# A change to a kernel

A Trainium2 kernel in Tile for eight cores. Each change is traced through the code before it is run; then its result is given, and at the end why.

## The inputs

From the reference program:

~~~python
D_MODEL = 1024
BATCH = 1
SEQ = 256
DEPTH = 1
RNN_WIDTH = 512
RNN_BLOCKS = 8
RNN_BLOCK = RNN_WIDTH // RNN_BLOCKS
RNN_CONV = 4
RG_C = 8.0
NSA_HEADS = 8
NSA_KV_HEADS = 2
HEAD_DIM = 64
NSA_GROUP = NSA_HEADS // NSA_KV_HEADS
NSA_WIDTH = NSA_HEADS * HEAD_DIM
KV_WIDTH = NSA_KV_HEADS * HEAD_DIM
N_NSA_BRANCHES = 3
CMP_LEN = 32
CMP_STRIDE = 16
CMP_HIDDEN = 128
SEL_LEN = 64
SEL_TOPK = 16
WINDOW = 512
Q_BLOCK = 128
SC_WIDTH = 512
SC_CONV = 3
N_MIXERS = 3
N_GROUPS = 4
EXPERTS_PER_GROUP = 8
N_EXPERTS = N_GROUPS * EXPERTS_PER_GROUP
EXPERT_HIDDEN = 256
TOPK_IN_GROUP = 2
IN_SPLITS = (RNN_WIDTH, RNN_WIDTH, NSA_WIDTH) + (KV_WIDTH,) * 6 + (NSA_HEADS * N_NSA_BRANCHES,) + (SC_WIDTH,) * 3 + (N_MIXERS * D_MODEL,)
IN_WIDTH = sum(IN_SPLITS)
RMS_EPS = 1e-6
NEG_INF = -1e30
FORCE_SCORE = 1e6
kernel_name = 'hybrid_rglru_nsa_shortconv_hmoe'
~~~

The reference program's inputs, by name, type and shape, before any split over the cores:

~~~text
x: bfloat16 [1, 256, 1024]
mix_norm: bfloat16 [1, 1024]
w_in: bfloat16 [1, 1024, 6936]
rnn_conv_w: bfloat16 [1, 4, 512]
rnn_conv_b: bfloat16 [1, 512]
rg_wa: bfloat16 [1, 8, 64, 64]
rg_ba: bfloat16 [1, 8, 64]
rg_wx: bfloat16 [1, 8, 64, 64]
rg_bx: bfloat16 [1, 8, 64]
rg_lambda: bfloat16 [1, 512]
cmp_pe: bfloat16 [1, 2, 32, 64]
cmp_w1: bfloat16 [1, 2, 2048, 128]
cmp_b1: bfloat16 [1, 2, 128]
cmp_w2: bfloat16 [1, 2, 128, 64]
cmp_b2: bfloat16 [1, 2, 64]
q_norm: bfloat16 [1, 64]
k_norm: bfloat16 [1, 3, 64]
sc_conv_w: bfloat16 [1, 3, 512]
w_rnn_out: bfloat16 [1, 512, 1024]
w_nsa_out: bfloat16 [1, 512, 1024]
w_sc_out: bfloat16 [1, 512, 1024]
w_out: bfloat16 [1, 1024, 1024]
ffn_norm: bfloat16 [1, 1024]
router_group_w: bfloat16 [1, 1024, 4]
router_group_b: bfloat16 [1, 4]
router_expert_w: bfloat16 [1, 1024, 32]
router_expert_b: bfloat16 [1, 32]
exp_w_gate: bfloat16 [1, 32, 1024, 256]
exp_w_up: bfloat16 [1, 32, 1024, 256]
exp_w_down: bfloat16 [1, 32, 256, 1024]
~~~

## The kernel

This version passes the check below.

~~~python
from concourse import mybir, bass
from concourse.masks import make_identity
F = mybir.dt.float32
B = mybir.dt.bfloat16
ACT = mybir.ActivationFunctionType
ALU = mybir.AluOpType
AX = mybir.AxisListType
SH = ("core_a", "core_b", "hbm")
GROUP = [list(range(8))]
EPS = 1e-6
def input_shard_spec():
    return {
        "rnn_conv_w": (None, None, SH), "rnn_conv_b": (None, SH),
        "rg_wa": (None, SH, None, None), "rg_ba": (None, SH, None),
        "rg_wx": (None, SH, None, None), "rg_bx": (None, SH, None),
        "rg_lambda": (None, SH), "sc_conv_w": (None, None, SH),
        "w_rnn_out": (None, None, SH), "w_nsa_out": (None, None, SH),
        "w_sc_out": (None, None, SH), "w_out": (None, None, SH),
        "cmp_w1": (None, None, SH, None), "ffn_norm": (None, SH), "router_group_w": (None, SH, None),
        "router_expert_w": (None, SH, None),
        "exp_w_gate": (None, SH, None, None), "exp_w_up": (None, SH, None, None),
        "exp_w_down": (None, SH, None, None),
    }
def kernel(tc, ins, outs):
    nc = tc.nc
    V, S, G, T = nc.vector, nc.scalar, nc.gpsimd, nc.tensor
    out = outs[0]
    w_in = ins["w_in"][0]
    pid = nc.sync.partition_id()
    grp = pid // 4
    sync = mybir.DependencyInfo(mybir.DependencyClass.Sync, mybir.DependencyReason.DATA)
    def after(ins_, *others):
        for o in others:
            tc.add_manual_dep(ins_.ins, o.ins.name, sync, reason="queue depth")
    with tc.sbuf_pool(name="sb", bufs=1) as sb, tc.psum_pool(name="ps", bufs=8) as pp:
        ET = mybir.EngineType
        order = tc.manual_schedule(engines={ET.Activation, ET.SP, ET.PE, ET.DVE})
        order.__enter__()
        def tile(shape, dt, name):
            return sb.tile(shape, dt, name=name)
        def ps(name, dt=F):
            return pp.tile([128, 512 if dt == F else 1024], dt, name=name, tag="bank", uniquify=True)
        LNEXP, TANH, SQRT = "natural_log_exp_and_others", "exp_and_others", "sqrt_and_others"
        I32 = mybir.dt.int32
        DEPTH = 3.6
        chain = []
        def load(out_, in_, *deps, depth=DEPTH):
            d = nc.sync.dma_start(out=out_, in_=in_)
            esz = 1
            for n_ in out_.shape:
                esz *= n_
            run = out_.shape[-1] * 2
            cost = max(0.06, esz * 2 / (330e3 if run >= 512 else 180e3))
            tot = cost
            for prev, pcst in reversed(chain):
                tot += pcst
                if tot > depth:
                    after(d, prev)
                    break
            after(d, *deps)
            chain.append((d, cost))
            return d
        x_t = tile([128, 2, 1024], B, "x_t")
        for a in range(2):
            load(x_t[:, a], ins["x"][0, 128 * a:128 * a + 128])
        idb = tile([128, 128], B, "idb")
        with tc.high_priority():
            make_identity(nc, idb[:])
        oneb = tile([128, 128], B, "oneb")
        V.memset(oneb[:], 1.0)
        junkb = tile([128, 512], B, "junkb")
        V.memset(junkb[:], 0.0)
        onef = tile([128, 128], F, "onef")
        V.memset(onef[:], 1.0)
        blk = tile([128, 128], F, "blk")
        V.memset(blk[:], 0.0)
        V.memset(blk[0:64, 0:64], 1.0)
        V.memset(blk[64:128, 64:128], 1.0)
        mneg = tile([128, 128], B, "mneg")
        V.memset(mneg[:], 0.0)
        ups = tile([128, 128], B, "ups")
        V.memset(ups[:], 1.0)
        mc = tile([128, 2, 15], F, "mc")
        V.memset(mc[:], 0.0)
        anym = tile([128, 2], F, "anym")
        V.memset(anym[:], 1.0)
        epst = tile([128, 1], F, "epst")
        V.memset(epst[:], EPS)
        kc2 = tile([128, 2, 304], B, "kc2")
        V.memset(kc2[:, :, 288:304], 0.0)
        ci = tile([128, 259], B, "ci")
        V.memset(ci[:, 0:3], 0.0)
        pidv = nc.vector.partition_id()
        G.affine_select(out=mneg[:], in_=mneg[:], compare_op=ALU.is_ge, fill=-1e30, base=0, pattern=[[-1, 128]], channel_multiplier=1)
        G.affine_select(out=mc[:], in_=mc[:], compare_op=ALU.is_ge, fill=-1e30, base=-31, pattern=[[128, 2], [-16, 15]], channel_multiplier=1)
        G.affine_select(out=anym[:], in_=anym[:], compare_op=ALU.is_ge, fill=0.0, base=-31, pattern=[[128, 2]], channel_multiplier=1)
        G.affine_select(out=ups[:], in_=ups[:], compare_op=ALU.is_gt, fill=0.0, base=0, pattern=[[1, 128]], channel_multiplier=-1)
        PE2 = tile([64, 2, 64], B, "PE2")
        PR = tile([16, 128], B, "PR")
        V.memset(PR[:], 0.0)
        gcol = tile([128, 8], B, "gcol")
        S.dma_start(out=gcol[:], in_=ins["mix_norm"][0].rearrange("(p k) -> p k", p=128))
        S.dma_start(out=PE2[:], in_=ins["cmp_pe"][0].rearrange("a l d -> (a l) d").unsqueeze(1).to_broadcast([64, 2, 64]))
        S.preload_act_table_set(LNEXP)
        S.dma_start(out=PR[8:9, :].rearrange("r (b d) -> r b d", b=2), in_=ins["q_norm"][:, :].unsqueeze(1).to_broadcast([1, 2, 64]))
        S.dma_start(out=PR[9:10, :], in_=ins["k_norm"][0, 1:3].rearrange("(o a) d -> o (a d)", o=1))
        G.dma_start(out=PR[0:4, 0:64], in_=ins["rnn_conv_w"][0])
        G.dma_start(out=PR[1:4, 64:128], in_=ins["sc_conv_w"][0])
        G.dma_start(out=PR[4:5, 0:64], in_=ins["rnn_conv_b"][:, :])
        G.dma_start(out=PR[5:6, 0:64], in_=ins["rg_ba"][0])
        G.dma_start(out=PR[6:7, 0:64], in_=ins["rg_bx"][0])
        G.dma_start(out=PR[7:8, 0:64], in_=ins["rg_lambda"][:, :])
        G.dma_start(out=PR[10:11, 0:64], in_=ins["k_norm"][0, 0:1])
        G.dma_start(out=PR[11:13, 0:64], in_=ins["cmp_b2"][0])
        G.dma_start(out=PR[13:15, :], in_=ins["cmp_b1"][0])
        wab = tile([64, 2, 64], B, "wab")
        G.dma_start(out=wab[:, 0], in_=ins["rg_wa"][0, 0])
        G.dma_start(out=wab[:, 1], in_=ins["rg_wx"][0, 0])
        ioti = tile([128, 256], I32, "ioti")
        G.iota(ioti[:], pattern=[[1, 256]], base=1, channel_multiplier=0)
        wk = w_in.rearrange("(p k) c -> p k c", p=128)
        def load_cols(t, specs):
            for dst, off, n in specs:
                load(t[:, :, dst:dst + n], wk[:, :, off:off + n] if isinstance(off, int) else wk[:, :, bass.ds(off, n)])
        w_cv = tile([128, 8, 256], B, "w_cv")
        load_cols(w_cv, [(0, 1536, 256)])
        cw1 = tile([128, 2, 4, 128], B, "cw1")
        load(cw1[0:64], ins["cmp_w1"][0].rearrange("a (l d) f -> d a l f", d=64))
        w_qk = tile([128, 8, 192], B, "w_qk")
        load_cols(w_qk, [(0, pid * 64 + 1024, 64), (64, grp * 64 + 1792, 64), (128, grp * 64 + 2048, 64)])
        w_rs = tile([128, 8, 320], B, "w_rs")
        load_cols(w_rs, [(0, pid * 64, 64), (64, pid * 64 + 2840, 64), (128, pid * 64 + 512, 64), (192, pid * 64 + 3352, 64)])
        w_v = tile([128, 8, 131], B, "w_v")
        load_cols(w_v, [(0, grp * 64 + 1920, 64), (64, grp * 64 + 2176, 64), (128, pid * 3 + 2304, 3)])
        cw2 = tile([128, 2, 64], B, "cw2")
        b2r = tile([1, 64], B, "b2r")
        load_cols(w_rs, [(256, pid * 64 + 2328, 64)])
        w_mg = tile([128, 8, 384], B, "w_mg")
        load_cols(w_mg, [(128 * j, pid * 128 + 3864 + 1024 * j, 128) for j in range(3)])
        wo = tile([128, 8, 128], B, "wo")
        won = tile([64, 8, 128], B, "won")
        load(wo[0:64], ins["w_rnn_out"][0].rearrange("(p r) c -> p r c", p=64))
        load(wo[64:128], ins["w_sc_out"][0].rearrange("(p r) c -> p r c", p=64))
        load(won[:], ins["w_nsa_out"][0].rearrange("(p r) c -> p r c", p=64))
        wout = tile([128, 8, 128], B, "wout")
        load(wout[:], ins["w_out"][0].rearrange("(p r) c -> p r c", p=128))
        fg = tile([128, 1], B, "fg")
        fgb = tile([128, 128], B, "fgb")
        wr = tile([128, 36], B, "wr")
        rb = tile([128, 36], B, "rb")
        wg = [tile([128, 8, 256], B, f"wg{e}") for e in range(4)]
        wu = [tile([128, 8, 256], B, f"wu{e}") for e in range(4)]
        wd = [tile([128, 2, 1024], B, f"wd{e}") for e in range(4)]
        ew = []
        for e in range(4):
            for t, nme in ((wg, "exp_w_gate"), (wu, "exp_w_up")):
                src = ins[nme][0, e].rearrange("(k p) c -> p k c", p=128)
                for h in range(4):
                    ew.append((t[e][:, 2 * h:2 * h + 2], src[:, 2 * h:2 * h + 2]))
        for c in range(2):
            for e in range(4):
                src = ins["exp_w_down"][0, e].rearrange("(k p) c -> p k c", p=128)
                for f in range(2):
                    ew.append((wd[e][:, f:f + 1, 512 * c:512 * c + 512], src[:, f:f + 1, 512 * c:512 * c + 512]))
        def load_experts(n, *deps):
            for i in range(min(n, len(ew))):
                load(*ew.pop(0), *(deps if i == 0 else ()), depth=3.2)
        load_experts(12)
        idf = tile([128, 128], F, "idf")
        V.tensor_copy(idf[:], idb[:])
        gcf = tile([128, 8], F, "gcf")
        V.tensor_copy(gcf[:], gcol[:])
        def warm(n):
            w = ps("warm")
            for _ in range(n):
                T.matmul(w[:], lhsT=oneb[:], rhs=junkb[:], start=True, stop=True)
        warm(5)
        ss = tile([128, 2], F, "ss")
        junk = tile([128, 1024], B, "junk")
        junk2 = tile([128, 1024], B, "junk2")
        V.scalar_tensor_tensor(junk2[:], x_t[:, 0], 1.0, x_t[:, 0], ALU.mult, ALU.mult, accum_out=ss[:, 0:1])
        S.activation(junk[:], x_t[:, 1], ACT.Square, accum_out=ss[:, 1:2])
        xk = x_t[:].rearrange("p a (d k) -> p a k d", k=8)
        xps = [ps(f"xp{k}", B) for k in range(4)]
        for a in range(2):
            for k in range(8):
                c = (k % 2) * 256 + 128 * a
                T.transpose(xps[k // 2][:, c:c + 128], xk[:, a, k], idb[:])
        prpe = ps("prpe", B)
        T.transpose(prpe[:, 0:64], PE2[:].rearrange("r b d -> r (b d)"), idb[0:64, 0:64])
        warm(1)
        rst = tile([128, 2], F, "rst")
        S.activation(rst[:], ss[:], ACT.Ln, scale=1.0 / 1024, bias=epst[:])
        S.activation(rst[:], rst[:], ACT.Exp, scale=-0.5)
        xhi = [tile([128, 256], B, f"xhi{k}") for k in range(8)]
        xlo = [tile([128, 256], B, f"xlo{k}") for k in range(8)]
        def hi(k):
            c = (k % 2) * 256
            if k in (2, 3, 6, 7):
                V.tensor_scalar(xhi[k][:], xps[k // 2][:, c:c + 256], gcf[:, k:k + 1], None, ALU.mult)
            else:
                S.activation(xhi[k][:], xps[k // 2][:, c:c + 256], ACT.Copy, scale=gcf[:, k:k + 1])
        def lo(k):
            c = (k % 2) * 256
            V.scalar_tensor_tensor(xlo[k][:], xps[k // 2][:, c:c + 256], gcf[:, k:k + 1], xhi[k][:], ALU.mult, ALU.subtract)
        hi(3)
        V.tensor_copy(kc2[:, :, 256:288], prpe[:, 0:64].rearrange("p (a l) -> p a l", a=2))
        dg = tile([128, 2, 128], F, "dg")
        rbp = ps("rbp")
        for a in range(2):
            V.tensor_scalar(dg[:, a], idf[:], rst[:, a:a + 1], None, ALU.mult)
            T.matmul(rbp[:, 128 * a:128 * a + 128], lhsT=onef[:], rhs=dg[:, a], start=True, stop=True)
        for k in (0, 1, 2, 4, 5, 7, 6):
            hi(k)
        S.copy(cw1[64:128], cw1[0:64])
        KO = (3, 0, 2, 1, 4, 7, 5, 6)
        rbc = tile([128, 256], F, "rbc")
        V.tensor_copy(rbc[:], rbp[:, 0:256])
        eu = tile([128, 2], F, "eu")
        G.tensor_scalar(eu[:], ss[:], 64 * EPS / 1024, 64 * EPS * EPS, ALU.mult, ALU.add)
        dge = tile([128, 2, 128], B, "dge")
        for a in range(2):
            G.tensor_scalar(dge[:, a], idb[:], eu[:, a:a + 1], None, ALU.mult)
        def proj(p, cols, rhs=xhi, start=True, stop=True, rows=slice(0, 128)):
            for k in KO:
                T.matmul(p[rows, 0:256], lhsT=cols(k), rhs=rhs[k][:], start=start and k == KO[0], stop=stop and k == KO[7])
        pcs = [ps("pc0"), ps("pc1")]
        for j in range(2):
            proj(pcs[j], lambda k: w_cv[:, k, 128 * j:128 * j + 128])
        lo(3)
        V.tensor_tensor(kc2[:, 0, 0:256], pcs[0][:, 0:256], rbc[:], ALU.mult)
        lo(0)
        V.tensor_tensor(kc2[:, 1, 0:256], pcs[1][:, 0:256], rbc[:], ALU.mult)
        kcs = tile([128, 2, 4, 17], B, "kcs")
        for j in range(2):
            V.tensor_copy(kcs[:, j], kc2[:, j, bass.ds(pidv * 4, 272)].rearrange("p (c l) -> p l c", l=16)[:, 0:4, :])
        cpay = tile([128, 2, 2, 17], F, "cpay")
        pcg = [ps("pcg0"), ps("pcg1")]
        for j in range(2):
            for l in range(4):
                for g in range(2):
                    T.matmul(pcg[g][:, 17 * j:17 * j + 17], lhsT=cw1[64 * g:64 * g + 64, j, l], rhs=kcs[64 * g:64 * g + 64, j, l], start=l == 0, stop=l == 3)
        V.tensor_copy(cpay[:, 0].rearrange("p a b -> p (a b)"), pcg[0][:, 0:34])
        S.copy(cpay[:, 1].rearrange("p a b -> p (a b)"), pcg[1][:, 0:34])
        ca = tile([128, 8, 68], F, "ca")
        with tc.collective(replica_groups=GROUP, shared_outs=[ca[:]], sems=1) as cc:
            i0 = cc.remote_dma_broadcast_einops(ca[:], cpay[:].rearrange("p g a b -> p (g a b)"), remote_sem=cc.sems[0], repeat="R p f -> S p R f")
            cc.wait_inc(cc.sems[0], i0, acquire=[ca[:]])
        G.dma_start(out=cw2[:], in_=ins["cmp_w2"][0].rearrange("a f d -> f a d"))
        G.dma_start(out=b2r[:], in_=ins["cmp_b2"][0, 1:2])
        G.dma_start(out=fg[:], in_=ins["ffn_norm"][0].rearrange("(p k) -> p k", p=128))
        G.dma_start(out=fgb[:], in_=ins["ffn_norm"][0].partition_broadcast(128))
        G.dma_start(out=wr[:, 0:4], in_=ins["router_group_w"][0])
        G.dma_start(out=wr[:, 4:36], in_=ins["router_expert_w"][0])
        G.dma_start(out=rb[:, 0:4], in_=ins["router_group_b"][0].partition_broadcast(128))
        G.dma_start(out=rb[:, 4:36], in_=ins["router_expert_b"][0].partition_broadcast(128))
        lo(2)
        wqq = tile([128, 8, 2, 64], B, "wqq")
        V.tensor_copy(wqq[:], w_qk[:, :, 0:64].unsqueeze(2).to_broadcast([128, 8, 2, 64]))
        pq, pk_ = ps("pq"), ps("pk_")
        cq = lambda k: wqq[:, k].rearrange("p a b -> p (a b)")
        ck = lambda k: w_qk[:, k, 64:192]
        proj(pk_, ck, stop=False)
        prp = ps("prp", B)
        T.transpose(prp[:, 0:15], PR[0:15, :], idb[0:15, 0:15])
        PT = tile([128, 15], F, "PT")
        def pc(i, lo=0, hi=128):
            return PT[lo:hi, i:i + 1]
        for k in (1, 4, 7, 5, 6):
            lo(k)
        V.tensor_copy(PT[:], prp[:, 0:15])
        dtap = tile([128, 4, 128], B, "dtap")
        for i in range(4):
            G.tensor_scalar(dtap[:, i], idb[:], pc(i), None, ALU.mult)
        proj(pq, cq, stop=False)
        proj(pk_, ck, rhs=xlo, start=False)
        proj(pq, cq, rhs=xlo, start=False)
        p5 = ps("p5")
        sqq = tile([128, 256], F, "sqq")
        sqk = tile([128, 256], F, "sqk")
        rsq = tile([128, 256], F, "rsq")
        rsk = tile([128, 256], F, "rsk")
        qn = tile([128, 256], F, "qn")
        kn = tile([128, 256], F, "kn")
        ssp = [ps("ssq"), ps("ssk")]
        def sumsq(sp, sq):
            T.matmul(sp[:, 0:256], lhsT=blk[:], rhs=sq[:], start=True, stop=False, skip_group_check=True)
            for a in range(2):
                T.matmul(sp[:, 128 * a:128 * a + 128], lhsT=oneb[:], rhs=dge[:, a], start=False, stop=a == 1, skip_group_check=True)
        S.activation(sqk[:], pk_[:, 0:256], ACT.Square)
        S.activation(sqq[:], pq[:, 0:256], ACT.Square)
        sumsq(ssp[1], sqk)
        sumsq(ssp[0], sqq)
        proj(p5, lambda k: w_rs[:, k, 0:128])
        hid = tile([128, 2, 16], B, "hid")
        zz = tile([128, 34], F, "zz")
        bt = tile([128, 2], F, "bt")
        z = tile([128, 2, 15], F, "z")
        z2 = tile([128, 2, 15], F, "z2")
        zv = zz[:].rearrange("p (a c) -> p a c", a=2)
        V.tensor_reduce(zz[:], ca[:, :, bass.ds(pidv // 4 * 34, 34)].rearrange("p r c -> p c r"), axis=AX.X, op=ALU.add)
        lam = tile([64, 4], F, "lam")
        hb = tile([64, 2], F, "hb")
        nrst = tile([128, 2], F, "nrst")
        V.tensor_scalar(lam[:, 0:1], pc(7, 0, 64), -1.0, None, ALU.mult)
        V.tensor_tensor(bt[:], zv[:, :, 16], PT[:, 13:15], ALU.add)
        V.tensor_tensor(lam[:, 1:2], lam[:, 0:1], pc(7, 0, 64), ALU.min)
        V.tensor_tensor(z[:], zv[:, :, 0:15], bt[:].unsqueeze(2).to_broadcast([128, 2, 15]), ALU.add)
        V.tensor_scalar(hb[:], PT[0:64, 5:7], 0.5, None, ALU.mult)
        V.tensor_tensor(z2[:], z[:], z[:], ALU.mult)
        V.tensor_scalar(nrst[:], rst[:], -1.0, None, ALU.mult)
        V.tensor_scalar(z2[:], z2[:], 0.044715, 1.0, ALU.mult, ALU.add)
        V.tensor_tensor(z2[:], z2[:], z[:], ALU.mult)
        S.activation(z2[:], z2[:], ACT.Exp, scale=-2 * 0.7978845608028654)
        S.activation(rsk[:], ssp[1][:, 0:256], ACT.Ln, scale=1.0 / 64)
        S.activation(rsk[:], rsk[:], ACT.Exp, scale=-0.5)
        S.activation(rsq[:], ssp[0][:, 0:256], ACT.Ln, scale=1.0 / 64)
        S.activation(rsq[:], rsq[:], ACT.Exp, scale=-0.5)
        S.activation(lam[:, 1:2], lam[:, 1:2], ACT.Exp)
        S.activation(lam[:, 1:2], lam[:, 1:2], ACT.Ln, bias=1.0)
        V.tensor_scalar(z2[:], z2[:], 1.0, None, ALU.add)
        V.reciprocal(z2[:], z2[:])
        V.tensor_tensor(hid[:, :, 0:15], z2[:], z[:], ALU.mult)
        pk = ps("pk")
        T.matmul(pk[0:64, 0:15], lhsT=cw2[:, 0], rhs=hid[:, 0, 0:15], start=True, stop=True)
        T.matmul(pk[0:15, 64:128], lhsT=hid[:, 1, 0:15], rhs=cw2[:, 1], start=True, stop=False)
        T.matmul(pk[0:15, 64:128], lhsT=oneb[0:1, 0:15], rhs=b2r[:], start=False, stop=True)
        kcp = tile([64, 15], F, "kcp")
        ksq = tile([64, 15], F, "ksq")
        kcn = tile([64, 15], F, "kcn")
        vc = tile([15, 64], B, "vc")
        V.scalar_tensor_tensor(kn[:], pk_[:, 0:256], pc(9), rsk[:], ALU.mult, ALU.mult)
        V.scalar_tensor_tensor(qn[:], pq[:, 0:256], pc(8), rsq[:], ALU.mult, ALU.mult)
        V.tensor_scalar(kcp[:], pk[0:64, 0:15], pc(11, 0, 64), None, ALU.add)
        V.tensor_tensor(ksq[:], kcp[:], kcp[:], ALU.mult)
        V.tensor_scalar(kcn[:], kcp[:], pc(10, 0, 64), None, ALU.mult)
        V.tensor_copy(vc[:], pk[0:15, 64:128])
        V.tensor_tensor(ci[0:64, 3:259], p5[0:64, 0:256], rbc[0:64, :], ALU.mult)
        xown = tile([128, 2, 128], B, "xown")
        V.tensor_copy(xown[:], x_t[:, :, bass.ds(pidv * 128, 128)])
        V.scalar_tensor_tensor(lam[:, 2:3], lam[:, 0:1], 0.0, lam[:, 1:2], ALU.max, ALU.add)
        V.tensor_scalar(lam[:, 2:3], lam[:, 2:3], 4.0, None, ALU.mult)
        V.tensor_scalar(lam[:, 3:4], lam[:, 2:3], -1.0, None, ALU.mult)
        mx = tile([128, 2, 3], F, "mx")
        nm = tile([128, 2, 3], F, "nm")
        sm = tile([128, 2, 3], F, "sm")
        fac = tile([128, 2, 3], F, "fac")
        ge = tile([128, 2, 3], F, "ge")
        krs = tile([128, 15], F, "krs")
        sc, P = {}, {}
        sps = {1: ps("s1"), 2: ps("s2")}
        pk2 = ps("pk2")
        for a in range(2):
            for j, r in ((1, 0), (2, 64)):
                o = sps[j][:, 128 * a:128 * a + 128 * (a + 1)]
                T.matmul(o, lhsT=qn[r:r + 64, 128 * a:128 * a + 128], rhs=kn[r:r + 64, 0:128 * (a + 1)], start=True, stop=False)
                sc[j, a] = o
            for j in (1, 2):
                T.matmul(sps[j][:, 256 * a:256 * a + 128], lhsT=idb[:], rhs=mneg[:], start=False, stop=True)
            if a == 0:
                T.matmul(pk2[:, 0:15], lhsT=onef[0:64, :], rhs=ksq[:], start=True, stop=True)
                S.activation(krs[:], pk2[:, 0:15], ACT.Ln, scale=1.0 / 64, bias=epst[:])
                S.activation(krs[:], krs[:], ACT.Exp, scale=-0.5)
                S.preload_act_table_set(TANH)
        for a in range(2):
            T.matmul(pk2[:, 16 + 16 * a:16 * a + 31], lhsT=qn[0:64, 128 * a:128 * a + 128], rhs=kcn[:], start=True, stop=True)
        s0 = pk2[:, 16:48]
        pcv, p6 = ps("pcv"), ps("p6")
        for i in range(4):
            T.matmul(pcv[0:64, 0:256], lhsT=dtap[0:64, i, 0:64], rhs=ci[0:64, i:i + 256], start=i == 0, stop=i == 3)
        ub = tile([64, 256], B, "ub")
        pv = ps("pv")
        for a in range(2):
            for k in KO:
                T.matmul(pv[:, 256 * a:256 * a + 131], lhsT=xhi[k][:, 128 * a:128 * a + 128], rhs=w_v[:, k], start=k == KO[0], stop=k == KO[7])
        proj(p6, lambda k: w_rs[:, k, 128:256])
        pri = ps("pri")
        def rowmax(j):
            for a in range(2):
                V.reduce_max(mx[:, a, j:j + 1], sc[j, a], axis=AX.X)
            V.tensor_scalar(nm[:, :, j:j + 1], mx[:, :, j:j + 1], -0.125, None, ALU.mult)
        def expo(j):
            for a in range(2):
                n = 15 if j == 0 else 128 * (a + 1)
                P[j, a] = tile([128, n], B, f"P{j}{a}")
                S.activation(P[j, a][:], sc[j, a], ACT.Exp, scale=0.125, bias=nm[:, a, j:j + 1], accum_out=sm[:, a, j:j + 1])
        def gate(j):
            V.scalar_tensor_tensor(fac[:, :, j], ge[:, :, j], 1.0, sm[:, :, j], ALU.add, ALU.mult)
            V.reciprocal(fac[:, :, j], fac[:, :, j])
            if j == 0:
                V.tensor_tensor(fac[:, :, 0], fac[:, :, 0], anym[:], ALU.mult)
            for a in range(2):
                V.tensor_scalar(P[j, a][:], P[j, a][:], fac[:, a, j:j + 1], None, ALU.mult)
        vt = tile([128, 2, 128], B, "vt")
        rowmax(1)
        expo(1)
        scm = tile([128, 2, 15], F, "scm")
        rowmax(2)
        V.tensor_scalar(ub[:], pcv[0:64, 0:256], pc(4, 0, 64), None, ALU.add)
        for j in range(2):
            T.matmul(pri[0:64, 256 * j:256 * j + 256], lhsT=wab[:, j], rhs=ub[:], start=True, stop=True)
        expo(2)
        V.tensor_tensor(scm[:], s0.rearrange("p (a c) -> p a c", a=2)[:, :, 0:15], krs[:].unsqueeze(1).to_broadcast([128, 2, 15]), ALU.mult)
        V.tensor_tensor(scm[:], scm[:], mc[:], ALU.add)
        V.reduce_max(mx[:, :, 0], scm[:], axis=AX.X)
        V.tensor_scalar(nm[:, :, 0:1], mx[:, :, 0:1], -0.125, None, ALU.mult)
        for a in range(2):
            sc[0, a] = scm[:, a]
        for a in range(2):
            S.activation(ge[:, a], pv[:, 256 * a + 128:256 * a + 131], ACT.Exp, scale=nrst[:, a:a + 1])
        expo(0)
        for a in range(2):
            S.activation(vt[:, a], pv[:, 256 * a:256 * a + 128], ACT.Copy, scale=rst[:, a:a + 1])
        rysh = tile([128, 256], F, "rysh")
        shb = tile([128, 2, 256], F, "shb")
        gate(1)
        V.tensor_tensor(rysh[:], p6[:, 0:256], rbc[:], ALU.mult)
        gl = tile([64, 256], F, "gl")
        S.activation(gl[:], rysh[0:64, :], ACT.Square, scale=0.044715 ** 0.5)
        G.tensor_tensor(shb[64:128, 0], rysh[64:128, :], rbc[64:128, :], ALU.mult)
        Tr = tile([64, 2, 256], F, "Tr")
        for j in range(2):
            S.activation(Tr[:, j], pri[0:64, 256 * j:256 * j + 256], ACT.Tanh, scale=0.5, bias=hb[:, j:j + 1])
        aa_ = tile([64, 256], F, "aa_")
        S.activation(aa_[:], Tr[:, 0], ACT.Exp, scale=lam[:, 3:4], bias=lam[:, 3:4])
        st = tile([64, 256], F, "st")
        S.activation(st[:], Tr[:, 0], ACT.Tanh, scale=lam[:, 2:3], bias=lam[:, 2:3])
        ry = rysh[0:64, :]
        iu = tile([64, 256], F, "iu")
        G.tensor_scalar(iu[:], Tr[:, 1], 1.0, None, ALU.add)
        G.tensor_tensor(iu[:], iu[:], ub[:], ALU.mult)
        PTs = tile([128, 6, 128], B, "PTs")
        blocks = [(j, a, kb) for j in (1, 2) for a in range(2) for kb in range(a + 1)]
        ptps = {}
        def ptr(j):
            ptp = ptps[j] = ps(f"ptp{j}", B)
            for i, (jj, a, kb) in enumerate(blocks):
                if jj == j:
                    T.transpose(ptp[:, 128 * (i % 3):128 * (i % 3) + 128], P[j, a][:, 128 * kb:128 * kb + 128], idb[:])
            return lambda: V.tensor_copy(PTs[:, 3 * (j - 1):3 * j].rearrange("p a b -> p (a b)"), ptp[:, 0:384])
        m2 = tile([64, 256], F, "m2")
        pm = []
        def merge_gate(j):
            pm.append(ps(f"pm{j}"))
            proj(pm[j], lambda k: w_mg[:, k, 128 * j:128 * j + 128])
        c1 = ptr(1)
        p7 = ps("p7")
        proj(p7, lambda k: w_rs[:, k, 256:320], rows=slice(64, 128))
        gate(2)
        V.scalar_tensor_tensor(gl[:], gl[:], 1.0, ry, ALU.add, ALU.mult)
        S.activation(gl[:], gl[:], ACT.Tanh, scale=0.7978845608028654)
        S.preload_act_table_set(SQRT)
        c2 = ptr(2)
        gate(0)
        PTc = tile([15, 256], B, "PTc")
        for a in range(2):
            T.transpose(ptps[2][0:15, 384 + 128 * a:512 + 128 * a], P[0, a][:], idb[:])
        merge_gate(0)
        c1()
        V.tensor_tensor(m2[:], aa_[:], aa_[:], ALU.mult)
        c2()
        V.scalar_tensor_tensor(m2[:], m2[:], 1.0, st[:], ALU.add, ALU.mult)
        V.tensor_copy(PTc[:], ptps[2][0:15, 384:640])
        V.tensor_tensor(ci[64:128, 3:259], p5[64:128, 0:256], shb[64:128, 0], ALU.mult)
        S.activation(m2[:], m2[:], ACT.Sqrt, scale=0.25)
        yp = ps("yp")
        for a in range(2):
            o = yp[0:64, 128 * a:128 * a + 128]
            mine = [(i, j, kb) for i, (j, aa, kb) in enumerate(blocks) if aa == a]
            for n, (i, j, kb) in enumerate(mine):
                T.matmul(o, lhsT=vt[:, kb, 64 * (j - 1):64 * j], rhs=PTs[:, i], start=n == 0, stop=False)
            T.matmul(o, lhsT=vc[:], rhs=PTc[:, 128 * a:128 * a + 128], start=False, stop=True)
        pcw = ps("pcw")
        for i in range(4):
            T.matmul(pcw[64:128, 0:256], lhsT=dtap[64:128, i, 64:128], rhs=ci[64:128, i:i + 256], start=i == 0, stop=i == 3)
        tg = [tile([128, 256], F, f"tg{j}") for j in range(3)]
        V.tensor_tensor(tg[0][:], pm[0][:, 0:256], rbc[:], ALU.mult)
        V.tensor_tensor(iu[:], iu[:], m2[:], ALU.mult)
        YN = tile([64, 256], B, "YN")
        S.copy(YN[:], yp[0:64, 0:256])
        S.preload_act_table_set(TANH)
        hh = tile([64, 256], F, "hh")
        V.tensor_tensor_scan(hh[:], aa_[:], iu[:], 0.0, ALU.mult, ALU.add)
        G.tensor_scalar(gl[:], gl[:], 1.0, None, ALU.add)
        G.tensor_tensor(gl[:], gl[:], ry, ALU.mult)
        V.tensor_tensor(shb[64:128, 1], pcw[64:128, 0:256], rbc[64:128, :], ALU.mult)
        RN = tile([64, 256], B, "RN")
        SC = tile([128, 256], B, "SC")
        V.scalar_tensor_tensor(RN[:], hh[:], 0.5, gl[:], ALU.mult, ALU.mult)
        m1 = V.tensor_tensor(SC[64:128, :], p7[64:128, 0:256], shb[64:128, 1], ALU.mult)
        load_experts(9, m1)
        for j in (1, 2):
            merge_gate(j)
        for j in (0, 1, 2):
            if j:
                V.tensor_tensor(tg[j][:], pm[j][:, 0:256], rbc[:], ALU.mult)
            S.activation(tg[j][:], tg[j][:], ACT.Tanh, scale=0.5)
        S.preload_act_table_set(LNEXP)
        RNa = tile([64, 8, 256], B, "RNa")
        SCa = tile([128, 8, 256], B, "SCa")
        YNa = tile([64, 8, 256], B, "YNa")
        spread = "R (p k) f -> S (R p) k f"
        with tc.collective(replica_groups=GROUP, shared_outs=[RNa[:], SCa[64:128], YNa[:]], sems=3) as cc:
            i0 = cc.remote_dma_broadcast_einops(YNa[:], YN[:], remote_sem=cc.sems[0], repeat=spread, sizes=dict(k=8))
            i1 = cc.remote_dma_broadcast_einops(RNa[:], RN[:], remote_sem=cc.sems[1], repeat=spread, sizes=dict(k=8))
            i2 = cc.remote_dma_broadcast_einops(SCa[64:128], SC[64:128, :], remote_sem=cc.sems[2], repeat=spread, sizes=dict(k=8))
            cc.wait_inc(cc.sems[0], i0, acquire=[YNa[:]])
            cc.wait_inc(cc.sems[1], i1, acquire=[RNa[:]])
            cc.wait_inc(cc.sems[2], i2, acquire=[SCa[64:128]])
        acc = tile([128, 256], F, "acc")
        tmp = [tile([128, 256], F, f"tmp{j}") for j in range(2)]
        mg = tile([128, 256], B, "mg")
        pj = [ps("pj0"), ps("pj1"), ps("pj2")]
        for j, (w, src) in enumerate(((won, YNa[:]), (wo[0:64], RNa[:]), (wo[64:128], SCa[64:128]))):
            for r in range(8):
                T.matmul(pj[j][:, 0:256], lhsT=w[:, r], rhs=src[:, r], start=r == 0, stop=r == 7)
        V.scalar_tensor_tensor(tmp[0][:], tg[1][:], 1.0, pj[0][:, 0:256], ALU.add, ALU.mult)
        V.scalar_tensor_tensor(tmp[1][:], tg[0][:], 1.0, pj[1][:, 0:256], ALU.add, ALU.mult)
        V.scalar_tensor_tensor(acc[:], tg[2][:], 1.0, pj[2][:, 0:256], ALU.add, ALU.mult)
        V.tensor_tensor(tmp[0][:], tmp[0][:], tmp[1][:], ALU.add)
        m1 = V.tensor_tensor(mg[:], acc[:], tmp[0][:], ALU.add)
        load_experts(9, m1)
        pxo = ps("pxo", B)
        for a in range(2):
            T.transpose(pxo[:, 128 * a:128 * a + 128], xown[:, a], idb[:])
        xoT = tile([128, 256], F, "xoT")
        V.tensor_copy(xoT[:], pxo[:, 0:256])
        fgf = tile([128, 1], F, "fgf")
        V.tensor_copy(fgf[:], fg[:])
        wrf = tile([128, 36], F, "wrf")
        V.tensor_scalar(wrf[:], wr[:], fgf[:], None, ALU.mult)
        rbf = tile([128, 36], F, "rbf")
        V.tensor_copy(rbf[:], rb[:])
        iot = tile([128, 256], F, "iot")
        V.tensor_copy(iot[:], ioti[:])
        warm(11)
        Ma = tile([128, 8, 256], B, "Ma")
        with tc.collective(replica_groups=GROUP, shared_outs=[Ma[:]], sems=1) as cc:
            i0 = cc.remote_dma_broadcast_einops(Ma[:], mg[:], remote_sem=cc.sems[0], repeat=spread, sizes=dict(k=8))
            cc.wait_inc(cc.sems[0], i0, acquire=[Ma[:]])
        x2 = tile([128, 2, 128], F, "x2")
        xg = tile([128, 2, 128], B, "xg")
        s37 = tile([128, 2, 37], F, "s37")
        pxT = ps("pxT")
        for r in range(8):
            T.matmul(pxT[:, 0:256], lhsT=wout[:, r], rhs=Ma[:, r], start=r == 0, stop=r == 7)
        x2T = tile([128, 256], F, "x2T")
        V.scalar_tensor_tensor(x2T[:], pxT[:, 0:256], 0.5, xoT[:], ALU.mult, ALU.add)
        sqT = tile([128, 256], B, "sqT")
        S.activation(sqT[:], x2T[:], ACT.Square)
        px = ps("px")
        plg = ps("plg")
        def xtok(a):
            for r in range(8):
                T.matmul(px[:, 128 * a:128 * a + 128], lhsT=Ma[:, r, 128 * a:128 * a + 128], rhs=wout[:, r], start=r == 0, stop=r == 7)
        xtok(0)
        for a in range(2):
            T.matmul(plg[:, 64 * a:64 * a + 36], lhsT=x2T[:, 128 * a:128 * a + 128], rhs=wrf[:], start=True, stop=True)
            T.matmul(plg[:, 64 * a + 36:64 * a + 37], lhsT=sqT[:, 128 * a:128 * a + 128], rhs=oneb[:, 0:1], start=True, stop=True)
        xtok(1)
        m1 = V.tensor_copy(s37[:], plg[:, 0:128].rearrange("p (a c) -> p a c", a=2)[:, :, 0:37])
        load_experts(1, m1)
        V.scalar_tensor_tensor(x2[:].rearrange("p a c -> p (a c)"), px[:, 0:256], 0.5, xown[:].rearrange("p a c -> p (a c)"), ALU.mult, ALU.add)
        m1 = V.tensor_tensor(xg[:], x2[:], fgb[:].unsqueeze(1).to_broadcast([128, 2, 128]), ALU.mult)
        warm(13)
        load_experts(48, m1)
        xa = tile([128, 8, 256], B, "xa")
        la = tile([128, 8, 74], F, "la")
        with tc.collective(replica_groups=GROUP, shared_outs=[xa[:], la[:]], sems=2) as cc:
            i1 = cc.remote_dma_broadcast_einops(la[:], s37[:].rearrange("p a c -> p (a c)"), remote_sem=cc.sems[1], repeat="R p f -> S p R f")
            i0 = cc.remote_dma_broadcast_einops(xa[:], xg[:].rearrange("p a c -> p (a c)"), remote_sem=cc.sems[0], repeat="R p f -> S p R f")
            cc.wait_inc(cc.sems[1], i1, acquire=[la[:]])
            cc.wait_inc(cc.sems[0], i0, acquire=[xa[:]])
        xav = xa[:].rearrange("p r (a c) -> p r a c", a=2)
        lg = tile([128, 2, 36], F, "lg")
        lav = la[:].rearrange("p r (a c) -> p a c r", a=2)
        sq2 = tile([128, 2], F, "sq2")
        V.tensor_reduce(sq2[:], lav[:, :, 36], axis=AX.X, op=ALU.add)
        V.tensor_reduce(lg[:], lav[:, :, 0:36], axis=AX.X, op=ALU.add)
        rs2 = tile([128, 2], F, "rs2")
        S.activation(rs2[:], sq2[:], ACT.Ln, scale=1.0 / 1024, bias=epst[:])
        S.activation(rs2[:], rs2[:], ACT.Exp, scale=-0.5)
        S.preload_act_table_set(TANH)
        for a in range(2):
            V.scalar_tensor_tensor(lg[:, a, 0:36], lg[:, a, 0:36], rs2[:, a:a + 1], rbf[:], ALU.mult, ALU.add)
        gmx = tile([128, 2], F, "gmx")
        gv = pidv // 2
        t8 = tile([128, 2, 8], F, "t8")
        for a in range(2):
            V.max(t8[:, a], lg[:, a, bass.ds(gv * 8 + 4, 8)])
        V.reduce_max(gmx[:], lg[:, :, 0:4], axis=AX.X)
        own = lg[:, :, bass.ds(pidv * 4 + 4, 4)]
        msk = tile([128, 2, 1], F, "msk")
        mk = tile([128, 2, 4], F, "mk")
        V.tensor_tensor(mk[:], own, t8[:, :, 1:2].to_broadcast([128, 2, 4]), ALU.is_ge)
        V.tensor_tensor(msk[:], lg[:, :, bass.ds(gv, 1)], gmx[:].unsqueeze(2), ALU.is_ge)
        mkb = tile([128, 2, 4], B, "mkb")
        ex = tile([128, 2, 5], F, "ex")
        V.tensor_tensor(ex[:, :, 0:4], own, t8[:, :, 0:1].to_broadcast([128, 2, 4]), ALU.subtract)
        V.tensor_tensor(mkb[:], mk[:], msk[:].to_broadcast([128, 2, 4]), ALU.mult)
        pps = ps("pps")
        pcn = ps("pcn")
        T.matmul(pps[:, 0:8], lhsT=ups[:], rhs=mkb[:].rearrange("p a e -> p (a e)"), start=True, stop=False, skip_group_check=True)
        T.matmul(pps[:, 4:8], lhsT=oneb[:], rhs=mkb[:, 0], start=False, stop=True, skip_group_check=True)
        T.matmul(pcn[:, 0:4], lhsT=oneb[:], rhs=mkb[:, 0], start=True, stop=False)
        T.matmul(pcn[:, 0:4], lhsT=oneb[:], rhs=mkb[:, 1], start=False, stop=True)
        warm(2)
        xn = [tile([128, 8, 128], B, f"xn{a}") for a in range(2)]
        S.activation(xn[1][:], xav[:, :, 1], ACT.Copy, scale=rs2[:, 1:2])
        gx = tile([128, 2, 4], F, "gx")
        V.tensor_scalar(xn[0][:], xav[:, :, 0], rs2[:, 0:1], None, ALU.mult)
        posm = tile([128, 8], F, "posm")
        V.scalar_tensor_tensor(posm[:], pps[:, 0:8], 1.0, mkb[:].rearrange("p a e -> p (a e)"), ALU.add, ALU.mult)
        cmax = tile([128, 1], F, "cmax")
        V.reduce_max(cmax[:], pcn[:, 0:4], axis=AX.X)
        cnti = tile([128, 1], mybir.dt.int32, "cnti")
        def make_sel(h, sel):
            V.tensor_tensor(sel[:].rearrange("p a e s -> p (a e) s"), iot[:, 32 * h:32 * h + 32].unsqueeze(1).to_broadcast([128, 8, 32]),
                            posm[:].unsqueeze(2).to_broadcast([128, 8, 32]), ALU.is_equal)
        sel0 = tile([128, 2, 4, 32], B, "sel0")
        make_sel(0, sel0)
        V.tensor_copy(cnti[:], cmax[:])
        V.tensor_tensor(ex[:, :, 4:5], t8[:, :, 1:2], t8[:, :, 0:1], ALU.subtract)
        V.tensor_scalar(ex[:], ex[:], 0.0, None, ALU.min)
        V.tensor_tensor(gx[:], lg[:, :, 0:4], gmx[:].unsqueeze(2).to_broadcast([128, 2, 4]), ALU.subtract)
        S.activation(ex[:], ex[:], ACT.Exp)
        S.activation(gx[:], gx[:], ACT.Exp)
        wt = tile([128, 8], F, "wt")
        gt = [tile([128, 8, 128], B, f"gt{a}") for a in range(2)]
        def moe_bufs(n):
            return dict(xs=[tile([128, 2, 128], B, f"xs{n}{i}") for i in range(4)], selw=tile([128, 2, 128], B, f"selw{n}"),
                        selT=tile([128, 2, 128], B, f"selT{n}"), ys=[tile([128, 256], B, f"ys{n}{c}") for c in range(4)],
                        sl=[tile([128, 64], F, f"sl{n}{e}") for e in range(4)],
                        hd=[tile([128, 2, 32], B, f"hd{n}{e}") for e in range(4)])
        def moe_pass(h, sel, bufs):
            xs, selw, selT, ys = bufs["xs"], bufs["selw"], bufs["selT"], bufs["ys"]
            for kk in range(4):
                p = ps(f"pg{h}{kk}")
                for k in range(2):
                    for a in range(2):
                        T.matmul(p[:, 128 * k:128 * k + 128], lhsT=xn[a][:, 2 * kk + k], rhs=sel[:, a].rearrange("p e s -> p (e s)"), start=a == 0, stop=a == 1)
                (V.tensor_copy if kk % 2 else S.copy)(xs[kk][:].rearrange("p a b -> p (a b)"), p[:, 0:256])
            if h == 0:
                gsum = tile([128, 2], F, "gsum")
                V.reduce_sum(gsum[:], gx[:], axis=AX.X)
                den = tile([128, 2], F, "den")
                V.scalar_tensor_tensor(den[:], ex[:, :, 4], 1.0, gsum[:], ALU.add, ALU.mult)
                V.reciprocal(den[:], den[:])
                V.scalar_tensor_tensor(wt[:].rearrange("p (a e) -> p a e", a=2), ex[:, :, 0:4], 0.5, den[:].unsqueeze(2).to_broadcast([128, 2, 4]), ALU.mult, ALU.mult)
            V.tensor_tensor(selw[:].rearrange("p a (e s) -> p (a e) s", e=4), sel[:].rearrange("p a e s -> p (a e) s"), wt[:].unsqueeze(2).to_broadcast([128, 8, 32]), ALU.mult)
            pd = [ps(f"pd{h}{c}") for c in range(4)]
            pgu = [ps(f"pgu{h}{i}") for i in range(4)]
            def up(e):
                sl, hd = bufs["sl"][e], bufs["hd"][e]
                for i, w in enumerate((wg, wu)):
                    p = pgu[2 * (e % 2) + i]
                    for f in range(2):
                        for k in range(8):
                            T.matmul(p[:, 32 * f:32 * f + 32], lhsT=w[e][:, k, 128 * f:128 * f + 128], rhs=xs[k // 2][:, k % 2, 32 * e:32 * e + 32], start=k == 0, stop=k == 7)
                    if i == 0:
                        S.activation(sl[:], p[:, 0:64], ACT.Tanh, scale=0.5)
                        V.scalar_tensor_tensor(sl[:], sl[:], 1.0, p[:, 0:64], ALU.add, ALU.mult)
                V.tensor_tensor(hd[:].rearrange("p a b -> p (a b)"), sl[:], p[:, 0:64], ALU.mult)
            def down(es, c):
                for f in range(2):
                    for e in es:
                        T.matmul(pd[c][32 * e:32 * e + 32, 0:256], lhsT=bufs["hd"][e][:, f], rhs=wd[e][:, f, 256 * c:256 * c + 256], start=f == 0, stop=f == 1, tile_position=(0, 32 * e))
            for e in range(4):
                up(e)
            p = ps(f"pst{h}", B)
            for a in range(2):
                T.transpose(p[:, 128 * a:128 * a + 128], selw[:, a], idb[:])
            V.tensor_copy(selT[:].rearrange("p a b -> p (a b)"), p[:, 0:256])
            down((0, 1, 2), 0)
            down((0, 1, 2), 1)
            for c in range(4):
                down((3,), c)
                if c < 2:
                    down((0, 1, 2), c + 2)
                (S.copy if c % 2 else V.tensor_copy)(ys[c][:], pd[c][:, 0:256])
            for a in range(2):
                for c in range(4):
                    p = ps(f"psc{h}{a}{c}")
                    o = gt[a][:, 2 * c:2 * c + 2].rearrange("p s f -> p (s f)")
                    T.matmul(p[:, 0:256], lhsT=selT[:, a], rhs=ys[c][:], start=True, stop=True)
                    if h > 0:
                        V.tensor_tensor(o, p[:, 0:256], o, ALU.add)
                    else:
                        (S.copy if c % 2 else V.tensor_copy)(o, p[:, 0:256])
        moe_pass(0, sel0, moe_bufs("a"))
        order.__exit__(None, None, None)
        cnt = nc.values_load(cnti[0:1, 0:1], engines=(mybir.EngineType.PE, mybir.EngineType.Activation, mybir.EngineType.DVE), min_val=0, max_val=256)
        selx = tile([128, 2, 4, 32], B, "selx")
        bufx = moe_bufs("x")
        with tc.If(cnt > 32, preferred_fallthrough_block=False):
            make_sel(1, selx)
            moe_pass(1, selx, bufx)
            with tc.If(cnt > 64):
                for h in range(2, 8):
                    make_sel(h, selx)
                    moe_pass(h, selx, bufx)
        order = tc.manual_schedule(engines={ET.Activation, ET.SP, ET.PE, ET.DVE})
        order.__enter__()
        yr = [tile([128, 8, 128], B, f"yr{a}") for a in range(2)]
        y4 = [tile([128, 4, 128], B, f"y4{a}") for a in range(2)]
        y2 = [tile([128, 2, 128], B, f"y2{a}") for a in range(2)]
        ysum = [tile([128, 128], B, f"ysum{a}") for a in range(2)]
        yo = [tile([128, 128], B, f"yo{a}") for a in range(2)]
        ya = [tile([128, 8, 128], B, f"ya{a}") for a in range(2)]
        with tc.collective(replica_groups=GROUP, shared_outs=[yr[0][:], yr[1][:], ya[0][:], ya[1][:]], sems=4) as cc:
            inc = [cc.remote_dma_broadcast_einops(yr[a][:], gt[a][:], remote_sem=cc.sems[a], rearrange="R p S f -> S p R f") for a in range(2)]
            for a in range(2):
                cc.wait_inc(cc.sems[a], inc[a], acquire=[yr[a][:]])
                pr = yr[a][:].rearrange("p (g two) f -> p g two f", two=2)
                V.tensor_tensor(y4[a][:], pr[:, :, 0], pr[:, :, 1], ALU.add)
                V.tensor_tensor(y2[a][:], y4[a][:, 0:2], y4[a][:, 2:4], ALU.add)
                V.tensor_tensor(ysum[a][:], y2[a][:, 0], y2[a][:, 1], ALU.add)
                V.tensor_tensor(yo[a][:], ysum[a][:], x2[:, a], ALU.add)
            inc = [cc.remote_dma_broadcast_einops(ya[a][:], yo[a][:], remote_sem=cc.sems[2 + a], repeat="R p f -> S p R f") for a in range(2)]
            for a in range(2):
                cc.wait_inc(cc.sems[2 + a], inc[a], acquire=[ya[a][:]])
        order.__exit__(None, None, None)
        for a in range(2):
            nc.sync.dma_start(out=out[0, 128 * a:128 * a + 128], in_=ya[a][:].rearrange("p r f -> p (r f)"))
~~~

## The check

Each version is built for the chip and then run in the instruction-level simulator with its race detector on. The run must end, and the outputs must be finite and agree with the reference within bounds. A version can fail by a data race, a semaphore race, a deadlock, NaN or inf, wrong values, a read of memory that it has not written, or a refusal by the build. The simulator fills memory that was never written with NaN and refuses most reads of bytes that still belong to an earlier tile. Tile gives a tile its slot at its first write; tiles of one tag take their slots in the order in which the code first writes them, while other ready work may be reordered; a deadlock over slots is found when the kernel is built.

## Change 1, to the kernel above

~~~diff
--- before.py
+++ after.py
@@ -613,13 +613,12 @@
         V.scalar_tensor_tensor(posm[:], pps[:, 0:8], 1.0, mkb[:].rearrange("p a e -> p (a e)"), ALU.add, ALU.mult)
         cmax = tile([128, 1], F, "cmax")
         V.reduce_max(cmax[:], pcn[:, 0:4], axis=AX.X)
-        cnti = tile([128, 1], mybir.dt.int32, "cnti")
+        cnti = tile([128, 1], I32, "cnti")
         def make_sel(h, sel):
             V.tensor_tensor(sel[:].rearrange("p a e s -> p (a e) s"), iot[:, 32 * h:32 * h + 32].unsqueeze(1).to_broadcast([128, 8, 32]),
                             posm[:].unsqueeze(2).to_broadcast([128, 8, 32]), ALU.is_equal)
         sel0 = tile([128, 2, 4, 32], B, "sel0")
         make_sel(0, sel0)
-        V.tensor_copy(cnti[:], cmax[:])
         V.tensor_tensor(ex[:, :, 4:5], t8[:, :, 1:2], t8[:, :, 0:1], ALU.subtract)
         V.tensor_scalar(ex[:], ex[:], 0.0, None, ALU.min)
         V.tensor_tensor(gx[:], lg[:, :, 0:4], gmx[:].unsqueeze(2).to_broadcast([128, 2, 4]), ALU.subtract)
@@ -629,7 +628,7 @@
         gt = [tile([128, 8, 128], B, f"gt{a}") for a in range(2)]
         def moe_bufs(n):
             return dict(xs=[tile([128, 2, 128], B, f"xs{n}{i}") for i in range(4)], selw=tile([128, 2, 128], B, f"selw{n}"),
-                        selT=tile([128, 2, 128], B, f"selT{n}"), ys=[tile([128, 256], B, f"ys{n}{c}") for c in range(4)],
+                        selT=tile([128, 264], B, f"selT{n}"), ys=tile([128, 8, 128], B, f"ys{n}"),
                         sl=[tile([128, 64], F, f"sl{n}{e}") for e in range(4)],
                         hd=[tile([128, 2, 32], B, f"hd{n}{e}") for e in range(4)])
         def moe_pass(h, sel, bufs):
@@ -670,28 +669,62 @@
             p = ps(f"pst{h}", B)
             for a in range(2):
                 T.transpose(p[:, 128 * a:128 * a + 128], selw[:, a], idb[:])
-            V.tensor_copy(selT[:].rearrange("p a b -> p (a b)"), p[:, 0:256])
+            V.tensor_copy(selT[:, 0:256], p[:, 0:256])
             down((0, 1, 2), 0)
             down((0, 1, 2), 1)
             for c in range(4):
                 down((3,), c)
                 if c < 2:
                     down((0, 1, 2), c + 2)
-                (S.copy if c % 2 else V.tensor_copy)(ys[c][:], pd[c][:, 0:256])
+                (S.copy if c % 2 else V.tensor_copy)(ys[:, 2 * c:2 * c + 2].rearrange("p s f -> p (s f)"), pd[c][:, 0:256])
+            if h == 0:
+                return
             for a in range(2):
                 for c in range(4):
                     p = ps(f"psc{h}{a}{c}")
                     o = gt[a][:, 2 * c:2 * c + 2].rearrange("p s f -> p (s f)")
-                    T.matmul(p[:, 0:256], lhsT=selT[:, a], rhs=ys[c][:], start=True, stop=True)
-                    if h > 0:
+                    T.matmul(p[:, 0:256], lhsT=selT[:, 128 * a:128 * a + 128], rhs=ys[:, 2 * c:2 * c + 2].rearrange("p s f -> p (s f)"), start=True, stop=True)
+                    if h > 1:
                         V.tensor_tensor(o, p[:, 0:256], o, ALU.add)
                     else:
                         (S.copy if c % 2 else V.tensor_copy)(o, p[:, 0:256])
-        moe_pass(0, sel0, moe_bufs("a"))
+        bufa = moe_bufs("a")
+        V.tensor_copy(bufa["selT"][:, 256:258], cmax[:].to_broadcast([128, 2]))
+        moe_pass(0, sel0, bufa)
+        warm(9)
+        sTa = tile([128, 8, 264], B, "sTa")
+        ysr = tile([128, 8, 128], B, "ysr")
+        yo = [tile([128, 128], B, f"yo{a}") for a in range(2)]
+        yf = [tile([128, 128], F, f"yf{a}") for a in range(2)]
+        ya = [tile([128, 8, 128], B, f"ya{a}") for a in range(2)]
+        with tc.collective(replica_groups=GROUP, shared_outs=[sTa[:, :, 0:258], ysr[:], ya[0][:], ya[1][:]], sems=4) as cc:
+            i0 = cc.remote_dma_broadcast_einops(sTa[:, :, 0:258], bufa["selT"][:, 0:258], remote_sem=cc.sems[0], repeat="R p f -> S p R f")
+            i1 = cc.remote_dma_broadcast_einops(ysr[:], bufa["ys"][:], remote_sem=cc.sems[1], rearrange="R p S f -> S p R f")
+            cc.wait_inc(cc.sems[0], i0, acquire=[sTa[:, :, 0:258]])
+            cc.wait_inc(cc.sems[1], i1, acquire=[ysr[:]])
+            po = [ps("po0"), ps("po1")]
+            for a in range(2):
+                for r in range(8):
+                    T.matmul(po[a][:, 0:128], lhsT=sTa[:, r, 128 * a:128 * a + 128], rhs=ysr[:, r], start=r == 0, stop=r == 7)
+                V.tensor_tensor(yo[a][:], po[a][:, 0:128], x2[:, a], ALU.add)
+            inc = [cc.remote_dma_broadcast_einops(ya[a][:], yo[a][:], remote_sem=cc.sems[2 + a], repeat="R p f -> S p R f") for a in range(2)]
+            for a in range(2):
+                V.tensor_tensor(yf[a][:], po[a][:, 0:128], x2[:, a], ALU.add)
+            call = tile([128, 1], F, "call")
+            V.reduce_max(call[:], sTa[:, :, 256:257].rearrange("p r o -> p (o r)"), axis=AX.X)
+            V.tensor_copy(cnti[:], call[:])
+            for a in range(2):
+                cc.wait_inc(cc.sems[2 + a], inc[a], acquire=[ya[a][:]])
         order.__exit__(None, None, None)
-        cnt = nc.values_load(cnti[0:1, 0:1], engines=(mybir.EngineType.PE, mybir.EngineType.Activation, mybir.EngineType.DVE), min_val=0, max_val=256)
+        for a in range(2):
+            nc.sync.dma_start(out=out[0, 128 * a:128 * a + 128], in_=ya[a][:].rearrange("p r f -> p (r f)"))
+        cnt = nc.values_load(cnti[0:1, 0:1], min_val=0, max_val=256)
         selx = tile([128, 2, 4, 32], B, "selx")
         bufx = moe_bufs("x")
+        yr = [tile([128, 8, 128], B, f"yr{a}") for a in range(2)]
+        y4 = tile([128, 4, 128], F, "y4")
+        yo2 = [tile([128, 128], B, f"yp{a}") for a in range(2)]
+        yb = [tile([128, 8, 128], B, f"yb{a}") for a in range(2)]
         with tc.If(cnt > 32, preferred_fallthrough_block=False):
             make_sel(1, selx)
             moe_pass(1, selx, bufx)
@@ -699,26 +732,16 @@
                 for h in range(2, 8):
                     make_sel(h, selx)
                     moe_pass(h, selx, bufx)
-        order = tc.manual_schedule(engines={ET.Activation, ET.SP, ET.PE, ET.DVE})
-        order.__enter__()
-        yr = [tile([128, 8, 128], B, f"yr{a}") for a in range(2)]
-        y4 = [tile([128, 4, 128], B, f"y4{a}") for a in range(2)]
-        y2 = [tile([128, 2, 128], B, f"y2{a}") for a in range(2)]
-        ysum = [tile([128, 128], B, f"ysum{a}") for a in range(2)]
-        yo = [tile([128, 128], B, f"yo{a}") for a in range(2)]
-        ya = [tile([128, 8, 128], B, f"ya{a}") for a in range(2)]
-        with tc.collective(replica_groups=GROUP, shared_outs=[yr[0][:], yr[1][:], ya[0][:], ya[1][:]], sems=4) as cc:
-            inc = [cc.remote_dma_broadcast_einops(yr[a][:], gt[a][:], remote_sem=cc.sems[a], rearrange="R p S f -> S p R f") for a in range(2)]
-            for a in range(2):
-                cc.wait_inc(cc.sems[a], inc[a], acquire=[yr[a][:]])
-                pr = yr[a][:].rearrange("p (g two) f -> p g two f", two=2)
-                V.tensor_tensor(y4[a][:], pr[:, :, 0], pr[:, :, 1], ALU.add)
-                V.tensor_tensor(y2[a][:], y4[a][:, 0:2], y4[a][:, 2:4], ALU.add)
-                V.tensor_tensor(ysum[a][:], y2[a][:, 0], y2[a][:, 1], ALU.add)
-                V.tensor_tensor(yo[a][:], ysum[a][:], x2[:, a], ALU.add)
-            inc = [cc.remote_dma_broadcast_einops(ya[a][:], yo[a][:], remote_sem=cc.sems[2 + a], repeat="R p f -> S p R f") for a in range(2)]
-            for a in range(2):
-                cc.wait_inc(cc.sems[2 + a], inc[a], acquire=[ya[a][:]])
-        order.__exit__(None, None, None)
-        for a in range(2):
-            nc.sync.dma_start(out=out[0, 128 * a:128 * a + 128], in_=ya[a][:].rearrange("p r f -> p (r f)"))
+            with tc.collective(replica_groups=GROUP, shared_outs=[yr[0][:], yr[1][:], yb[0][:], yb[1][:]], sems=4) as cc:
+                inc = [cc.remote_dma_broadcast_einops(yr[a][:], gt[a][:], remote_sem=cc.sems[a], rearrange="R p S f -> S p R f") for a in range(2)]
+                for a in range(2):
+                    cc.wait_inc(cc.sems[a], inc[a], acquire=[yr[a][:]])
+                    V.tensor_tensor(y4[:], yr[a][:, 0:4], yr[a][:, 4:8], ALU.add)
+                    V.tensor_tensor(y4[:, 0:2], y4[:, 0:2], y4[:, 2:4], ALU.add)
+                    V.tensor_tensor(y4[:, 0], y4[:, 0], y4[:, 1], ALU.add)
+                    V.tensor_tensor(yo2[a][:], y4[:, 0], yf[a][:], ALU.add)
+                inc = [cc.remote_dma_broadcast_einops(yb[a][:], yo2[a][:], remote_sem=cc.sems[2 + a], repeat="R p f -> S p R f") for a in range(2)]
+                for a in range(2):
+                    cc.wait_inc(cc.sems[2 + a], inc[a], acquire=[yb[a][:]])
+            for a in range(2):
+                nc.sync.dma_start(out=out[0, 128 * a:128 * a + 128], in_=yb[a][:].rearrange("p r f -> p (r f)"))
~~~

### Trace

1. The hunks in order.
 - `cnti` keeps its shape and dtype under `I32`; its early `V.tensor_copy(cnti[:], cmax[:])` goes.
 - `moe_bufs`: `selT` becomes [128, 264] bf16, and `ys` becomes one [128, 8, 128] tile.
 - `moe_pass`: writes `selT[:, 0:256]` and `ys[:, 2c:2c+2]`, returns early at h == 0, and adds into `gt` only for h > 1.
 - New after pass 0: `sTa`, `ysr`, `yo`, `yf`, `ya`, `call`, banks `po0` and `po1`, `warm(9)`, and a collective with four semaphores.
 - The output DMAs now precede the branch; `values_load` loses its engine list.
 - New before the branch: `yr`, `y4`, `yo2`, `yb`. The old final collective moves, changed, into `tc.If(cnt > 32)`, with a second pair of output DMAs.

2. Layout of the new product. Pass 0 transposes `selw[:, a]`, [128 tokens, 128 slots], so `selT[:, 128a:128a+128]` is [slot, token]. Each core broadcasts that, so `sTa[slot, r, token]` holds core r's weights. `ys[:, 2c:2c+2]` takes 256 columns of `pd[c]`. Columns 0 to 255 go to blocks 0 and 1, and columns 768 to 1023 to blocks 6 and 7. `rearrange="R p S f -> S p R f"` gives core S block S from every R. The product for r = 0, 3 and 7 contracts slots of one core with outputs of the same core. `start=r == 0, stop=r == 7` accumulates the eight. The values are the old combine with the core sum moved into PSUM.

3. Is the count written before it travels? `V.tensor_copy(bufa["selT"][:, 256:258], cmax[:].to_broadcast([128, 2]))` precedes `moe_pass(0, sel0, bufa)` on the same manually scheduled engine. It follows `V.reduce_max(cmax[:], ...)`. Columns 0 to 255 come from the transpose copy, so all 258 sent columns are written. Columns 258 to 263 are never sent or read. Counts lie in 0..256, and bf16 has eight significant bits, so every integer there is exact. `call` reduces `sTa[:, :, 256:257]` over r = 0..7, which makes `cnt` equal on all cores. Cores cannot disagree about entering the inner collective.

4. PSUM slots. Pass 0 first writes four `pg` banks, then four `pgu`, then `pst0`, then `pd0` to `pd3`, and after them `warm`, `po0`, `po1`. `pst0` can take a bank once the `pg` copies are done, and the `pd` tiles can take released banks too. The `warm` tile has no reader and needs only its own matmuls to finish. `po0` and `po1` take two banks, each 128 fp32 columns, well within 512. `yo` and `yf` both read `po`, so both banks stay live until the `yf` adds; nothing in between needs another bank. No slot cycle appears.

5. Operands. The matmul inputs are bf16 SBUF, and `po` is fp32 PSUM. Each VectorE add has one PSUM tensor, `po[a]`, and one SBUF tensor, `x2[:, a]`. The Trainium skill says a second PSUM tensor would read as zeros; only one is present. `yf` is fp32 in SBUF. All are legal.

6. Overflow branch. At h == 1 the else arm writes every block of `gt`, c = 0..3 for both a, before `h > 1` adds to it. `wt` was written at h == 0 ahead of the return. `y4` is summed 8 to 4 to 2 to 1, then `yf[a]` is added, so pass 0 plus residual enters once. The reuse of `y4` between a = 0 and a = 1 is tracked per tile. Both pairs of output DMAs name the same DRAM rows. The second must follow the first, and dependency tracking over writes covers that if it includes `out`. How remote semaphores behave around a skipped branch is not in the printed lines.

7. SBUF space. `sb` has `bufs=1` and every tile its own name, so each holds its own bytes per partition; tiles on fewer partitions still cost all. With 32-byte rounding, in code order:
 - `x_t` to `ci` 9120; `PE2`, `PR`, `gcol`, `wab`, `ioti` 1824: 10944.
 - `w_cv` 4096, `cw1` 2048, `w_qk` 3072, `w_rs` 5120, `w_v` 2112, `cw2` and `b2r` 384, `w_mg` 6144, `wo`, `won`, `wout` 6144: 40064.
 - `fg`, `fgb`, `wr`, `rb` 480; twelve expert tiles of 4096 are 49152: 89696.
 - `idf`, `gcf`, `ss`, `junk`, `junk2` 4672; `rst`, `xhi`, `xlo`, `dg`, `rbc`, `eu`, `dge` 10816: 105184.
 - `kcs`, `cpay`, `ca`, `wqq`, `PT`, `dtap` 5888; `sqq` to `kn` 6144; `hid` to `nrst` 608; `kcp` to `vc` 320; `xown` 512; softmax statistics 224; `ub` 512; `P` 1600: 120992.
 - `vt` to `iu` 9856; `PTs` to `SC` 8704; `RNa`, `SCa`, `YNa` 12288: 151840.
 - `acc`, `tmp`, `mg` 3584; `xoT` to `iot` 2400; `Ma` 4096; `x2` to `sqT` 3392: 165312.
 - `xa` 4096, `la` 2368, router tiles 608, `xn` 4096, `gx` to `sel0` 640, `wt` 32, `gt` 4096: 181248.
 - Old buffers "a" 6656, `gsum` and `den` 64, `selx` 512, buffers "x" 6656: 195136.

8. The old tail was `yr` 4096, `y4` 2048, `y2` 1024, `ysum` 512, `yo` 512, `ya` 4096, which is 12288. The passing total is 207424. The Trainium skill's SBUF page gives 224 KiB active less 16 KiB of descriptor scratch, 229376 - 16384 = 212992. The passing kernel fits with 5568 bytes to spare, consistent with that limit.

9. The new tail: two `selT` growths of 32 give 64; `sTa` 8·264·2 = 4224; `ysr` 2048; `yo` 512; `yf` 1024; `ya` 4096; `call` 32; `yr` 4096; `y4` 2048; `yo2` 512; `yb` 4096. These are 22752 bytes. The total is 195136 + 22752 = 217888, which is 4896 above 212992. Could rounding explain it? The padding over all tiles is a few hundred to about a thousand bytes, so dropping it does not recover 4896.

10. Could tiles share? `ya` and `yb`, or `yr` and `ysr`, have separate names, and without `offset=` the pool shares slots only within a tag. `yr`, `yb` and `yo2` are written only in the branch, but the branch is still built and its tiles still need addresses.

11. Weighing. The dataflow in steps 2 to 6 holds as printed. The space total passes the usable 208 KiB by 4896 bytes, and this is met at the build, on every schedule. A second, weaker risk is the collective inside `tc.If`, whose handling the printed lines do not show. The forecast is a refusal for lack of SBUF space, with doubt over the exact size of the reserve.

Verdict before the run: the build refuses it (chance of passing: 27 in 100).

### Result

The version was refused by the build.

~~~text
ValueError: Not enough space for pool "sb" with 212.78125 kb per partition, max_allocated=0 in MemoryType.SB. There was 207.8740234375 kb per partition left
Pool allocated at kernel.py:35
~~~

## Trying a fix

Steps 7 to 9 found this. Their 217888 bytes are the message's 212.78125 kb demanded by "sb"; the 207.8740234375 kb left is 212863 bytes. The shortfall is 5025 bytes. Sharing finished local scratch supplies it and leaves every remote buffer separate.

~~~diff
--- before.py
+++ after.py
@@ -178,5 +178,5 @@
         ss = tile([128, 2], F, "ss")
         junk = tile([128, 1024], B, "junk")
-        junk2 = tile([128, 1024], B, "junk2")
+        junk2 = junk
         V.scalar_tensor_tensor(junk2[:], x_t[:, 0], 1.0, x_t[:, 0], ALU.mult, ALU.mult, accum_out=ss[:, 0:1])
         S.activation(junk[:], x_t[:, 1], ACT.Square, accum_out=ss[:, 1:2])
@@ -720,6 +720,6 @@
             nc.sync.dma_start(out=out[0, 128 * a:128 * a + 128], in_=ya[a][:].rearrange("p r f -> p (r f)"))
         cnt = nc.values_load(cnti[0:1, 0:1], min_val=0, max_val=256)
-        selx = tile([128, 2, 4, 32], B, "selx")
-        bufx = moe_bufs("x")
+        selx = sel0
+        bufx = dict(bufa, selT=tile([128, 264], B, "selTx"), ys=tile([128, 8, 128], B, "ysx"))
         yr = [tile([128, 8, 128], B, f"yr{a}") for a in range(2)]
         y4 = tile([128, 4, 128], F, "y4")
~~~

Reusing xs, selw, sl and hd saves 4096 bytes, selx 512 and junk2 2048: 6656 in all, leaving 211232 against 212863. Pass 0 has finished with those tiles before the branch rewrites them, and nothing reads junk. The sent selT and ys stay separate. Ordinary tracked reuse brings little risk; the main doubt is a fault that the refusal hid, such as the collective inside tc.If or the repeated output DMAs. Chance of passing: 77 in 100.

The patched version passed the check.

The pass confirms that the saved bytes are enough for the build; the patched version was not run on a chip. The patch cures the fault and keeps the whole change. It gives up an overlap: the `ACT.Square` into `junk` now waits for the VectorE write through `junk2`. Neither hunk was tested alone, and by the count neither is enough alone: the first saves 2048 bytes and the second 4608, both below 5025. `wqq`, finished after `proj(pq, cq, rhs=xlo, start=False)`, could serve the branch's local `ys` through a view.

## Why change 1 failed

The pool gives each tile name its own slot, one with `bufs=1`, and a tile written only under `tc.If` still counts. The limit is the space the message reports as left; the Trainium skill's SBUF page gives only the rounder figure of about 208 KiB after the descriptor scratch. Before the change the old tail left 5439 bytes free, which is what protected these lines.

On a chip. The build refuses this version, so no program exists and nothing reaches a chip.

The trace in hindsight. The forecast was right. Step 9 decided it: its total equals the message's to the byte.

Step 8's "212992" as the limit is false: the message leaves 212863. Hence "5568 bytes to spare" is 5439, and "4896 above 212992" in step 9 is 5025 above 212863; step 11's "by 4896 bytes" is likewise 5025. The finding stands.

Step 9's remark on dropping padding needed no estimate, since the message's total includes the padding. Step 11's "doubt over the exact size of the reserve" is settled by the message. Step 6's ordering of the two output DMAs was conditional on unseen tracking, and the collective inside `tc.If` was left open. The patched version keeps both and passes the check, but whether its run took the branch is not shown.

To carry over. When a change adds tiles to a `bufs=1` pool with only a few KiB free, add up every tile in bytes per partition, those written only inside `tc.If` included, and see whether a buffer past its last read can serve instead.
